# A change to a kernel

A Trainium2 kernel in Tile. Each change is traced through the code before it is run; then its result is given, and at the end why.

## The inputs

From the reference program:

~~~python
D_MODEL = 1024
BATCH = 1
SEQ = 512
DEPTH = 2
NUM_MIXERS = 4
RMS_EPS = 1e-6
ROPE_THETA = 500000.0
ATTN_BLOCK = 128
SSM_D_INNER = 2 * D_MODEL
SSM_HEAD_DIM = 64
SSM_N_HEADS = SSM_D_INNER // SSM_HEAD_DIM
SSM_D_STATE = 128
SSM_N_GROUPS = 8
SSM_CONV = 4
SSM_CHUNK = 128
SSM_BC_DIM = SSM_N_GROUPS * SSM_D_STATE
SSM_CONV_DIM = SSM_D_INNER + 2 * SSM_BC_DIM
SSM_IN_COLS = SSM_D_INNER + SSM_CONV_DIM + SSM_N_HEADS
SSM_DT_MIN = 0.001
SSM_DT_MAX = 0.1
MLA_N_HEADS = 16
MLA_Q_LORA = 3 * D_MODEL // 8
MLA_KV_LORA = D_MODEL // 4
MLA_NOPE_DIM = 128
MLA_ROPE_DIM = 64
MLA_V_DIM = 128
MLA_QK_DIM = MLA_NOPE_DIM + MLA_ROPE_DIM
MLA_WIDTH = MLA_N_HEADS * MLA_V_DIM
MLA_IN_COLS = MLA_Q_LORA + MLA_KV_LORA + MLA_ROPE_DIM + MLA_WIDTH
FOX_N_HEADS = 16
FOX_HEAD_DIM = 128
FOX_WIDTH = FOX_N_HEADS * FOX_HEAD_DIM
FOX_IN_COLS = 3 * FOX_WIDTH + FOX_N_HEADS + FOX_WIDTH
FOX_F_BIAS_MEAN = 3.0
DIL_CONFIGS = ((128, 1), (512, 4), (2048, 16))
DIL_N_HEADS = 8
~~~

The reference program's inputs, by name, type and shape:

~~~text
x: float32 [1, 512, 1024]
norm_w: float32 [2, 1024]
final_norm_w: float32 [1024]
ssm_in_w: float32 [1, 1024, 6176]
ssm_conv_w: float32 [1, 4, 4096]
ssm_conv_b: float32 [1, 4096]
ssm_dt_bias: float32 [1, 32]
ssm_A_log: float32 [1, 32]
ssm_D: float32 [1, 32]
ssm_norm_w: float32 [1, 2048]
ssm_out_w: float32 [1, 2048, 1024]
mla_in_w: float32 [1, 1024, 2752]
mla_q_norm_w: float32 [1, 384]
mla_kv_norm_w: float32 [1, 256]
mla_uq_w: float32 [1, 384, 3072]
mla_ukv_w: float32 [1, 256, 4096]
mla_out_w: float32 [1, 2048, 1024]
fox_in_w: float32 [0, 1024, 8208]
fox_f_bias: float32 [0, 16]
fox_out_w: float32 [0, 2048, 1024]
dil_in_w: float32 [0, 1024, 10240]
dil_out_w: float32 [0, 1024, 1024]
~~~

## The kernel

This version passes the check below. Parts that the changes do not touch are left out, as marked.

~~~python
import functools
import itertools
from contextlib import ExitStack
import numpy as np
import concourse.bass as bass
import concourse.tile as tile
from concourse import mybir
F32 = mybir.dt.float32
F32R = mybir.dt.float32r
AF = mybir.ActivationFunctionType
ALU = mybir.AluOpType
P = 128
T = 512
D = 1024
KD = D // P
NCH = T // P
EPS = 1e-6
NG = 8
NH = 32
MH = 16
QL, KVL = 384, 256
# ... lines 22 to 25 left out
K_N = 2048
U_IN, U_OUT0, U_M1, U_MZ, U_OUT1 = 0, 48, 64, 70, 86
S0P = (13.82, 14.2, 15.4, 15.6, 17.62)
SU = (0.64, 1.42)
P0 = (6.0, 6.8, 11.91, 15.25, 17.25, 24.88, 34.5)
P1 = (1.0, 2.4, 3.8, 12.0, 18.2)
# ... lines 32 to 46 stand in the diff
        self.st = net.st.pop(g)
        tri = lambda ap: ap.rearrange("p (c h) -> p c h", c=NCH)
        self.dt, self.dend, self.dtot = tri(net.dt[:]), tri(net.dend), tri(net.dtot)
        self.xw = self.wk.tile([P, 3, 4, 64], F32, tag="xw", name=net.nm("xw"), bufs=1)
        self.xdt = []
    def cb(self):
        nc, net, wk, v = self.nc, self.net, self.wk, self.nc.vector
        B, C = self.st["B"], self.st["C"]
        ch = lambda ap: ap.rearrange("p (c s) -> p c s", c=NCH)
        pb = net.ssd_aux()
        for c in range(3):
            s = slice(c * P, (c + 1) * P)
            nc.tensor.transpose(pb[:, s], B[:, s], net.ident)
        self.BT = wk.tile([P, 3 * P], F32, tag="BT", name=net.nm("BT"), bufs=1)
        nc.scalar.copy(self.BT[:], pb[:, :3 * P])
        pc = net.ssd_aux()
        for c in range(NCH):
# ... lines 64 to 66 left out
        v.tensor_tensor(ch(cb[:]), ch(pc[:]), net.triu[:, None, :].to_broadcast([P, NCH, P]), op=ALU.mult)
        for L in self.L:
            v.tensor_tensor(L[:], L[:], cb[:], op=ALU.mult)
    def x(self, j):
        nc, net, wk, v = self.nc, self.net, self.wk, self.nc.vector
        x = self.st[f"x{j}"]
        px = net.ssd_aux()
        for c in range(NCH):
# ... lines 75 to 77 left out
        xp = wk.tile([P, NCH, 2, 64], F32, tag="xdt", name=net.nm("xdt"), bufs=2)
        v.tensor_tensor(xp[:], px[:].rearrange("p (c h d) -> p c h d", c=NCH, h=2),
                        self.dt[:, :, h0:h0 + 2].unsqueeze(3).to_broadcast([P, NCH, 2, 64]), op=ALU.mult)
        v.tensor_tensor(self.xw[:, :, 2 * j:2 * j + 2, :], xp[:, :3],
                        self.dend[:, :3, h0:h0 + 2].unsqueeze(3).to_broadcast([P, 3, 2, 64]), op=ALU.mult)
        self.xdt.append(xp)
    def states(self):
        nc, net, wk, v = self.nc, self.net, self.wk, self.nc.vector
        ps = [net.ssd_aux(), net.ssd_aux()]
# ... lines 87 to 91 left out
        for c in range(3):
# ... lines 93 to 95 left out
            else:
                d = self.dtot[:, c, 4 * self.g:4 * self.g + 4].unsqueeze(2).to_broadcast([P, 4, 64])
                v.tensor_tensor(s[:], self.S[-1][:], d, op=ALU.mult)
                v.tensor_tensor(flat(s[:]), pp[c], flat(s[:]), op=ALU.add)
            self.S.append(s)
    def y(self):
        nc, net, wk, v, g = self.nc, self.net, self.wk, self.nc.vector, self.g
        C = self.st["C"]
        yds, yos, Es = [], [], []
        for j in range(2):
            E = wk.tile([P, T], F32, tag="E", name=net.nm("E"), bufs=2)
            h0 = 4 * g + 2 * j
            nc.sync.dma_start(E[:64, :], net.ea_d[h0:h0 + 1, :].to_broadcast([64, T]))
            nc.sync.dma_start(E[64:, :], net.ea_d[h0 + 1:h0 + 2, :].to_broadcast([64, T]))
            Es.append(E)
        for j in range(2):
            yo = net.ssd_aux()
            for c in range(1, NCH):
# ... lines 114 to 117 left out
        for j in range(2):
            yd = net.ps.tile([P, T], F32, tag="yd", name=net.nm("yd"), bufs=2)
            for c in range(NCH):
# ... lines 121 to 125 left out
        for j in range(2):
            E, yo, yd = Es[j], yos[j], yds[j]
            y = net.o16.tile([P, T], F32, tag="o", name=net.nm("y"))
            v.tensor_tensor(E[:, P:], yo[:, P:], E[:, P:], op=ALU.mult)
            d = net.cols[:, C_D + 2 * g + j:C_D + 2 * g + j + 1]
            v.scalar_tensor_tensor(y[:], self.st[f"x{j}"][:], d, yd[:], op0=ALU.mult, op1=ALU.add)
            v.tensor_tensor(y[:, P:], y[:, P:], E[:, P:], op=ALU.add)
            v.tensor_tensor(y[:], y[:], self.st[f"z{j}"][:], op=ALU.mult)
            self.ys.append(y)
class Net:
    def __init__(self, ctx, tc, t):
        self.ctx, self.tc, self.nc, self.t = ctx, tc, tc.nc, t
        self.n = 0
    def nm(self, s):
        self.n += 1
        return f"{s}_{self.n}"
    def build(self):
# ... lines 143 to 146 left out
        self.whi = pool("whi", 3)
        self.wlo = pool("wlo", 3)
        self.act = pool("act", 8)
        self.o16 = pool("o16", 16)
# ... lines 151 to 155 left out
        self.cols = const.tile([P, C_N], F32, name="cols")
        self.ident = const.tile([P, P], F32, name="ident")[:]
        self.rows = const.tile([P, 2 * NH], F32, name="rows")
        self.phase, self.group, self.before, self.head = "", [], [], None
        self.wqueue = nc.sync
        self.wq = []
# ... lines 162 to 167 stand in the diff
        for i in range(16):
            self.wq.append(("w", U_OUT0 + i))
        for i in range(6):
            self.wq.append(("w", U_M1 + i))
        self.wq += [("w", U_MZ + i) for i in range(3)] + [("ua", 0), ("w", U_MZ + 3), ("ub", 0), ("uc", 0), ("w", U_MZ + 4)]
        out = [("w", U_OUT1 + i) for i in range(16)]
        for h in range(14):
            j = h // 2 + 1
            self.wq += [("ua", j)] if h % 2 == 0 else [("ub", j), ("uc", j)]
            if h < 11:
                self.wq.append(("w", U_MZ + 5 + h))
            self.wq += [out.pop(0) for _ in range({11: 1, 12: 1, 13: 2}.get(h, 0))]
        self.wq += out
        with tc.tile_pool(name="ps_s", bufs=1, space=bass.MemoryType.PSUM) as ps, \
                tc.tile_pool(name="ssm", bufs=2) as wk:
            self.ps, self.wk = ps, wk
            self.ssm()
        with tc.tile_pool(name="ps_m", bufs=1, space=bass.MemoryType.PSUM, reuse_waits="tile") as ps, \
                tc.tile_pool(name="mla", bufs=2, reuse_waits="tile") as wk:
# ... lines 187 to 202 stand in the diff
        return i
    def S(self, out, in_, **k):
        if self.phase != "S":
            self.before = self.group
            self.phase, self.group = "S", []
        i = self.nc.scalar.activation(out, in_, AF.Silu, **k)
        self.link(i, self.before)
        self.group.append(i)
        return i
    def sched(self, feed, pieces=()):
        pieces = sorted(pieces, key=lambda p: p[0])
# ... lines 214 to 233 stand in the diff
        raw = self.wraw.tile([P, n], F32, tag="raw", name=self.nm("raw"))
        self.wqueue.dma_start(raw[:], self.t[kind][idx])
        return raw
    def split_weight(self, raw, cuts=()):
        nc = self.nc
        n = raw.shape[1]
        hi = self.whi.tile([P, n], F32R, tag="hi", name=self.nm("whi"))
# ... lines 241 to 247 stand in the diff
        return self.ps.tile([P, n], F32, tag="mm", name=self.nm("mm"), bufs=3)
    def passes(self, w, xh, xl, ks, base=0):
        hi, lo = w
        seq = []
        for k in range(ks):
            c = slice(base + k * P, base + (k + 1) * P)
            seq += [(hi[:, c], xh[k][:]), (hi[:, c], xl[k][:]), (lo[:, c], xh[k][:])]
        return seq
    def gemm(self, ps, w, xh, xl, ks, base=0):
        seq = self.passes(w, xh, xl, ks, base)
        for i, (a, b) in enumerate(seq):
            self.nc.tensor.matmul(ps, a, b, start=i == 0, stop=i == len(seq) - 1)
            if i % 6 == 5 and i < len(seq) - 1:
                yield 6 * 0.216
    def gemm2(self, ps, ws, xh, xl, ks):
        seqs = [self.passes(w, xh, xl, ks) for w in ws]
        for k in range(ks):
            for p, seq in zip(ps, seqs):
                for i in range(3 * k, 3 * k + 3):
                    self.nc.tensor.matmul(p, seq[i][0], seq[i][1], start=i == 0, stop=i == 3 * ks - 1)
# ... lines 268 to 274 stand in the diff
        lo = pool.tile([P, n], F32R, tag=tagp + "l", name=self.nm(tagp + "l"))
        nc.scalar.copy(hi[:], src)
        nc.vector.tensor_tensor(lo[:], src, hi[:].bitcast(F32), op=ALU.subtract)
        return hi, lo
    def rstd_of(self, pssum, n, pool=None, tags=("r0", "rt", "rr")):
# ... lines 280 to 283 left out
        self.E(r0[:], pssum, AF.Ln, scale=1.0 / n)
        self.E(r0[:], r0[:], AF.Exp, scale=-0.5)
        nc.vector.scalar_tensor_tensor(t[:], pssum, -0.5 / n, r0[:], op0=ALU.mult, op1=ALU.mult)
        nc.vector.tensor_tensor(t[:], t[:], r0[:], op=ALU.mult)
        nc.vector.scalar_tensor_tensor(r[:], t[:], 1.5, r0[:], op0=ALU.add, op1=ALU.mult)
        return r
    def eps_of(self, n):
        nc = self.nc
        if n not in self.epst:
            e = self.const.tile([P, 1], F32, name=f"eps{n}")
            nc.vector.memset(e[:], EPS * n / P)
# ... lines 295 to 297 left out
    def sumsq(self, tiles, n, pstag, pool=None, tags=("r0", "rt", "rr"), after=None):
        nc = self.nc
        acc = None
        for x in tiles:
# ... lines 302 to 305 left out
            if acc is None:
                acc = self.nrm.tile([P, T], F32, tag="sqa", name=self.nm("sqa"))
                nc.vector.tensor_scalar(acc[:], sq[:], self.eps_of(n), None, op0=ALU.add)
            else:
                nc.vector.tensor_tensor(acc[:], acc[:], sq[:], op=ALU.add)
        pool = pool or self.nrm
        hi = pool.tile([P, T], F32R, tag=tags[0], name=self.nm("sqh"))
        lo = pool.tile([P, T], F32R, tag=tags[1], name=self.nm("sql"))
        nc.scalar.copy(hi[:], acc[:])
        nc.vector.tensor_tensor(lo[:], acc[:], hi[:].bitcast(F32), op=ALU.subtract)
        ps = self.ps.tile([P, T], F32, tag=pstag, name=self.nm("pssq"), bufs=self.bufs[pstag])
        nc.tensor.matmul(ps[:], self.onesr[:], hi[:], start=True, stop=False)
        nc.tensor.matmul(ps[:], self.onesr[:], lo[:], start=False, stop=True)
        return ps[:]
    def ssm(self):
        tc, nc, t, wk = self.tc, self.nc, self.t, self.wk
        self.epst = {}
        self.st = {}
        self.bufs = {"aux": 3, "yd": 2, "mm": 3}
# ... lines 325 to 330 left out
        self.phase, self.group = "E", [self.head]
        raws = [self.wraw.tile([P, D], F32, tag="raw", name=self.nm("raw")) for _ in range(2)]
        self.wload = 2
        for k in range(KD):
# ... lines 335 to 337 left out
            if k % 2 == 0:
                s = slice(k * P, (k + 2) * P)
                for i, raw in enumerate(raws):
                    nc.sync.dma_start(raw[:, s], t["w"][i, :, s])
# ... lines 342 to 352 left out
        ws = [self.split_weight(raw, (256, 512, 768)) for raw in raws]
        for k in range(KD):
            a = self.o16.tile([P, T], F32R, tag="o", name=self.nm("vh"))
            b = self.o16.tile([P, T], F32R, tag="o", name=self.nm("vl"))
            last = nc.scalar.activation(a[:], self.xs[k][:], AF.Copy, scale=nw[:, k:k + 1])
            if k % 2 == 0:
                for w in ws:
                    next(w)
            nc.vector.scalar_tensor_tensor(b[:], self.xs[k][:], nw[:, k:k + 1], a[:].bitcast(F32), op0=ALU.mult,
                                           op1=ALU.subtract)
# ... lines 363 to 369 stand in the diff
        def norm0():
            pss = self.sumsq([x[:] for x in self.xs], D, "aux", after=last)
            box.append(self.rstd_of(pss, D))
        dt = self.ssm_dt(wdt, aux, vh, vl, lambda: box[0])
        step = lambda: next(dt, None)
        self.sched(self.ssm_in(0, None, None, (vh, vl, lambda: box[0] if box else None, 6)),
                   list(zip(S0P, (step, norm0, step, self.flush, step))))
        r = box[0]
        uh, ul = [], []
        def scaled():
            k = len(uh)
            u = wk.tile([P, T], F32, tag="u", name=self.nm("u"), bufs=3)
            nc.vector.scalar_tensor_tensor(u[:], self.xs[k][:], col(C_NW0 + k), r[:], op0=ALU.mult, op1=ALU.mult)
            a, b = self.split(u[:], "a", self.act)
# ... lines 384 to 387 left out
        for g in range(NG):
            ys, q = [], []
            pieces = [] if g == 0 else [(GN, late)]
            if g == 0:
                begin = lambda: q.append(SSD(self, 0, self.lexp(0), ys))
                pieces += [(SU[0] + SU[1] * k, scaled) for k in range(KD)]
                pieces += [(P0[0], step), (P0[1], step), (P0[1] + 0.1, begin)]
                at = P0[2:]
            else:
                q.append(SSD(self, g, self.lexp(g), ys))
                at = P1
            pieces += [(at[0], lambda: q[0].cb()), (at[1], lambda: q[0].x(0)), (at[2], lambda: q[0].x(1)),
                       (at[3], lambda: q[0].states()), (at[4], lambda: q[0].y())]
            if g + 1 < NG:
                mid = (vh, vl, lambda: r, MID) if g == 0 else (uh, ul, None, 0)
                self.sched(self.ssm_in(g + 1, uh, ul, mid), pieces)
                self.silus(g + 1)
                late = functools.partial(lambda g, ys: gn.extend(self.gnorm(g, ys)), g, ys)
            else:
                self.part = []
                pieces.append((G7, lambda: gn.extend(self.gnorm(g, ys))))
                self.sched(self.out_half(gn, 0, U_OUT0, [t["x"][k] for k in range(KD)]), pieces)
        self.run(self.out_half(gn, 1, U_OUT0, None))
        self.h = self.part
    def out_half(self, o, half, base, resid):
        nc = self.nc
        hs, ls = [], []
        for k in range(8):
            a, b = self.split(o[8 * half + k][:], "a", self.act)
            hs.append(a)
            ls.append(b)
        def add(m, ps):
            if half == 0:
# ... lines 421 to 424 left out
            nc.vector.tensor_tensor(r[:], ps[:], r[:], op=ALU.add)
        for m in range(KD - 2):
            w = self.weight("w", base + 8 * half + m)
            ps = self.mm()
            yield from self.gemm(ps[:], w, hs, ls, 8)
            add(m, ps)
            yield 6 * 0.216
        ws = [self.weight("w", base + 8 * half + m) for m in (KD - 2, KD - 1)]
        ps = [self.mm(), self.mm()]
        yield from self.gemm2([p[:] for p in ps], ws, hs, ls, 8)
        for i in range(2):
            add(KD - 2 + i, ps[i])
    def ssm_dt(self, wdt, aux, vh, vl, r):
        nc, wk, t = self.nc, self.wk, self.t
        w4 = wk.tile([P, KD, 4, NH], F32R, name="w4", bufs=1)
        for i in (0, 2):
            nc.scalar.copy(w4[:, :, i, :], wdt[:])
            nc.vector.tensor_tensor(w4[:, :, i + 1, :], wdt[:], w4[:, :, i, :].bitcast(F32), op=ALU.subtract)
        ps = aux()
# ... lines 444 to 450 left out
        nc.vector.tensor_tensor(d0[:], ps[:], r()[:], op=ALU.mult)
        yield
        pt = aux()
        for c in range(NCH):
            nc.tensor.transpose(pt[:, c * P:(c + 1) * P], d0[:, c * P:(c + 1) * P], self.ident)
        d1 = wk.tile([P, NCH, 4, NH], F32, name="d1", tag="u", bufs=3)
        nc.scalar.copy(d1[:].rearrange("p c a h -> p (c a h)"), pt[:])
        v = nc.vector
        sh = [P, NCH, NH]
        z = small("dz")
        z3 = z[:].rearrange("p (c h) -> p c h", c=NCH)
        v.tensor_tensor(z3, d1[:, :, 0, :], d1[:, :, 1, :], op=ALU.add)
        v.tensor_tensor(z3, z3, self.rows[:, None, 0:NH].to_broadcast(sh), op=ALU.add)
# ... lines 464 to 468 left out
        self.E(e[:], e[:], AF.Exp, scale=-1.0)
        v.tensor_scalar(y[:], e[:], 2.0, None, op0=ALU.add)
        v.reciprocal(y[:], y[:])
        v.tensor_tensor(y[:], y[:], e[:], op=ALU.mult)
        v.tensor_tensor(e[:], y[:], y[:], op=ALU.mult)
        v.tensor_scalar(q[:], e[:], 2.0 / 15, None, op0=ALU.mult)
        for n in (13, 11, 9, 7, 5, 3):
            v.scalar_tensor_tensor(q[:], q[:], 2.0 / n, e[:], op0=ALU.add, op1=ALU.mult)
        v.scalar_tensor_tensor(q[:], q[:], 2.0, y[:], op0=ALU.add, op1=ALU.mult)
        v.scalar_tensor_tensor(dt[:], z[:], 0.0, q[:], op0=ALU.max, op1=ALU.add)
        self.dt = dt
        nea = small("nea", NH)
        self.E(nea[:], self.rows[:, NH:2 * NH], AF.Exp)
        a4 = wk.tile([P, NCH, 4, NH], F32, name="a4", tag="u", bufs=3)
        v.scalar_tensor_tensor(a4[:, :, 0, :], dt[:].rearrange("p (c h) -> p c h", c=NCH), -1.0,
                               nea[:, None, :].to_broadcast(sh), op0=ALU.mult, op1=ALU.mult)
        v.tensor_copy(a4[:, :, 1:, :], a4[:, :, 0:1, :].to_broadcast([P, NCH, 3, NH]))
        a = small("da")
        v.tensor_copy(a[:].rearrange("p (c h) -> p c h", c=NCH), a4[:, :, 0, :])
        yield
        pa = aux()
        for c in range(NCH):
# ... lines 491 to 494 left out
        nc.scalar.copy(acT[:], pa[:])
        self.E(eac[:], acT[:], AF.Exp)
# ... lines 497 to 502 left out
        for c in range(NCH):
            nc.tensor.transpose(pq[:, c * P:(c + 1) * P], acT[:, c * P:(c + 1) * P], self.ident)
        self.ac = small("ac")
        v.tensor_copy(self.ac[:].rearrange("p (c h) -> p c h", c=NCH),
                      pq[:].rearrange("p (c a h) -> p c a h", c=NCH, a=4)[:, :, 0, :])
        pd = aux()
        nc.tensor.matmul(pd[:, 0:P], self.slow, a[:], start=True, stop=True)
        nc.tensor.matmul(pd[:, P:2 * P], self.ones, a[:], start=True, stop=True)
        de = small("dec", 2 * P)
        self.E(de[:], pd[:, :2 * P], AF.Exp)
        self.dend = de[:, :P]
        self.dtot = de[:, P:]
    def ssm_in(self, g, uh, ul, early):
        nc, wk = self.nc, self.wk
        col = lambda i: self.cols[:, i:i + 1]
        out, wait = {}, self.wait
        for i, (name, ct) in enumerate((("B", 16 + g), ("C", 24 + g), ("x0", 2 * g), ("x1", 2 * g + 1),
# ... lines 520 to 535 left out
            wait.append(functools.partial(self.ssm_evac, g, i, name, ct, ps, r, out))
# ... lines 537 to 540 left out
        self.st[g] = out
    def flush(self, n=8):
        while self.wait and n:
            self.wait.pop(0)()
            n -= 1
    def ssm_evac(self, g, i, name, ct, ps, r, out):
        nc, wk = self.nc, self.wk
# ... lines 548 to 550 left out
        src = ps
        if r is not None:
            src = o if i >= 4 else wk.tile([P, T], F32, tag="u", name=self.nm("raw"), bufs=3)
            nc.vector.tensor_tensor(src[:], ps[:], r()[:], op=ALU.mult)
        if i < 4:
            nc.scalar.activation(o[:], src[:], AF.Identity, bias=col(C_CB + ct), scale=col(C_CW + 4 * ct + 3))
            for d in (1, 2, 3):
                nc.vector.scalar_tensor_tensor(o[:, d:], src[:, :T - d], col(C_CW + 4 * ct + 3 - d),
                                               o[:, d:], op0=ALU.mult, op1=ALU.add)
        elif r is None:
            nc.scalar.copy(o[:], ps[:])
    def silus(self, g):
        for n in ("B", "C", "x0", "x1", "z0", "z1"):
            o = self.st[g][n]
            self.S(o[:], o[:])
    def lexp(self, g):
        nc, wk, v = self.nc, self.wk, self.nc.vector
        ac3 = self.ac[:].rearrange("p (c h) -> p c h", c=NCH)
        Ls = []
        for h in range(4):
            hh = 4 * g + h
            L = wk.tile([P, T], F32, tag="L", name=self.nm("L"), bufs=4)
            nc.sync.dma_start(L[:], self.ac_d[hh:hh + 1, :].to_broadcast([P, T]))
            on_act = h < LA[g > 1]
            for c in range(NCH):
                s = slice(c * P, (c + 1) * P)
                if on_act:
                    nc.scalar.activation(L[:, s], L[:, s], AF.Relu, bias=ac3[:, c, hh:hh + 1], scale=-1.0)
                else:
                    v.tensor_scalar(L[:, s], L[:, s], ac3[:, c, hh:hh + 1], 0.0, op0=ALU.subtract, op1=ALU.min)
            self.E(L[:], L[:], AF.Exp, scale=-1.0 if on_act else 1.0)
            Ls.append(L)
        return Ls
    def gnorm(self, g, ys):
        pss = self.sumsq([y[:] for y in ys], 256, "aux")
        r = self.rstd_of(pss, 256)
        for j, y in enumerate(ys):
            self.nc.vector.scalar_tensor_tensor(y[:], y[:], self.cols[:, C_SNW + 2 * g + j:C_SNW + 2 * g + j + 1], r[:],
                                                op0=ALU.mult, op1=ALU.mult)
        return ys
    def bank(self, name):
        return self.ps.tile([P, T], F32, tag="b", name=self.nm(name), bufs=8)
    def mla(self):
        tc, nc, t, wk = self.tc, self.nc, self.t, self.wk
        v = nc.vector
        self.bufs = {"b": 8}
# ... lines 597 to 601 left out
        hd = self.dram.tile([NCH, P, D], F32, name="hd")
        turned = hd[:].rearrange("c (j a) d -> a (c j) d", a=32)
        vh, vl = [], []
        for k in range(KD):
            h = self.h[k]
            a = self.act.tile([P, T], F32R, tag="ah", name=self.nm("vh"))
            b = self.act.tile([P, T], F32R, tag="al", name=self.nm("vl"))
            nc.scalar.activation(a[:], h[:], AF.Copy, scale=col(C_NW1 + k))
            v.scalar_tensor_tensor(b[:], h[:], col(C_NW1 + k), a[:].bitcast(F32), op0=ALU.mult, op1=ALU.subtract)
            vh.append(a)
            vl.append(b)
        cq = []
        pend = []
        for i in range(6):
            w = self.weight("w", U_M1 + i)
            ps = self.bank("mm")
            self.run(self.gemm(ps[:], w, vh, vl, KD))
# ... lines 619 to 621 left out
            if i >= 2:
                for k in (2 * i - 4, 2 * i - 3):
                    ht = wk.tile([P, T], F32, tag="ph", name=self.nm("ht"))
                    v.transpose(ht[:], self.h[k][:])
                    for b in range(4):
                        m = slice(32 * b, 32 * b + 32)
                        nc.sync.dma_start(turned[:, :, k * P + 32 * b:k * P + 32 * b + 32],
                                          ht[m, :].rearrange("a (j b) -> a j b", b=32))
            pend.append(ps)
            while pend and i >= NU:
# ... lines 632 to 649 stand in the diff
            yield from self.gemm(ps[:], w, vh, vl, KD)
            z = self.o16.tile([P, T], F32, tag="o", name=self.nm("z"))
            v.tensor_tensor(z[:], ps[:], r1[:], op=ALU.mult)
            zt.append(z)
            yield 8 * 0.216
# ... lines 655 to 665 stand in the diff
            ps = self.bank("mm")
# ... lines 667 to 699 stand in the diff
            for half in range(2):
                ps = self.bank("mm")
                for c2 in range(2):
                    c = 2 * half + c2
                    s = slice(c * P, (c + 1) * P)
                    seq = []
                    for k in range(2):
                        wc = slice(k * 256, k * 256 + 256)
                        seq += [(kh[k][:, s], wh[:, wc]), (kh[k][:, s], wl[:, wc]), (kl[k][:, s], wh[:, wc])]
                    for i, (a, b) in enumerate(seq):
                        nc.tensor.matmul(ps[:, c2 * 256:(c2 + 1) * 256], a, b, start=i == 0, stop=i == 5)
# ... lines 711 to 722 stand in the diff
            s = slice(b * P, (b + 1) * P)
            ps = self.bank("s")
            if b:
                seq = [(qa, kk[:, 0]), (qa, kk[:, 1]), (qb, kk[:, 0]), (r, k1), (r, k2)]
                for k, (x, y) in enumerate(seq):
# ... lines 728 to 732 left out
                nc.tensor.matmul(both, r[:, s], k12[:, :, :P], start=False, stop=True)
            p = self.res.tile([P, n], F32, tag="res", name=self.nm("p"))
            st = wk.tile([P, 4], F32, tag="st", name=self.nm("st"), bufs=8)
            mask = self.mask[:, T - n:]
            if b == 0:
# ... lines 738 to 756 stand in the diff
                    g = ("sqa", "r0", "rt", "sq")[kb]
                    pl = self.nrm.tile([P, T], F32R, tag=g, name=self.nm("pl"), bufs=SQ if g == "sq" else 1)
                else:
                    pl = wk.tile([P, n], F32R, tag=f"pl{kb}", name=self.nm("pl"), bufs=1)
                pl = pl[:, :n]
                nc.sync.dma_start(pl.bitcast(F32), pd[h % 2][kb * P:(kb + 1) * P, kb * P:])
                back[h, kb] = pl
        def turn(h, kb):
            n = T - kb * P
# ... lines 766 to 779 stand in the diff
            for k, (x, y) in enumerate(seq):
                nc.tensor.matmul(po[:, kb * P:], x, y, start=kb == 0 and k == 0, stop=kb == NCH - 1 and k == 2)
            if kb == NCH - 1:
                v.tensor_tensor(zt[h][:], po[:], zt[h][:], op=ALU.mult)
        def chain(*gs):
            for g in gs:
                yield from g
        self.hh = []
        def out0():
            yield from self.out_tok(zt, 0, hd)
        def norm(tiles, n, cw):
            at = (wk, ("qh", "ql", "s2"))
            pss = self.sumsq([x[:] for x in tiles], n, "b", *at)
            r = self.rstd_of(pss, n, *at)
            hs, ls = [], []
            for i, x in enumerate(tiles):
                v.scalar_tensor_tensor(x[:], x[:], col(cw + i), r[:], op0=ALU.mult, op1=ALU.mult)
                a = wk.tile([P, T], F32R, tag="ch", name=self.nm("ch"), bufs=5)
                b = wk.tile([P, T], F32R, tag="cl", name=self.nm("cl"), bufs=5)
                nc.scalar.copy(a[:], x[:])
                v.tensor_tensor(b[:], x[:], a[:].bitcast(F32), op=ALU.subtract)
                hs.append(a)
                ls.append(b)
            return hs, ls
        def steps(h):
            return [functools.partial(score, h, b) for b in range(NCH)] + [functools.partial(fetch, h)]
        outg = out0()
        self.run(zgemm(0))
        qh, ql = norm(cq[:3], QL, C_QW)
# ... lines 809 to 815 stand in the diff
        nc.scalar.copy(k1[lo, :], kr[lo, :])
        nc.scalar.copy(k2[hi, :], kr[hi, :])
        v.tensor_tensor(k2[lo, :], kr[lo, :], k1[lo, :].bitcast(F32), op=ALU.subtract)
        v.tensor_tensor(k1[hi, :], kr[hi, :], k2[hi, :].bitcast(F32), op=ALU.subtract)
        fa = front_a(0)
        self.run(itertools.islice(fa, 4))
# ... lines 822 to 879 stand in the diff
            r = self.hh[c][n]
            v.tensor_tensor(r[:, a:b], ps[:, a:b], r[:, a:b], op=ALU.add)
            if half == 0:
                return
            st = ss[c]
            sq = self.nrm.tile([P, T], F32, tag="sq", name=self.nm("sqt"), bufs=SQ)
# ... lines 886 to 892 stand in the diff
                x, sm = st[:, m:m + 1], st[:, 1:2]
                self.E(st[:, 4:5], x, AF.Ln, bias=sm)
                self.E(st[:, 5:6], st[:, 4:5], AF.Exp, scale=-0.5)
                v.tensor_scalar(st[:, 6:7], x, sm, -0.5, op0=ALU.add, op1=ALU.mult)
            v.tensor_tensor(r[:, a:b], r[:, a:b], self.fw[n][:, a:b], op=ALU.mult)
            if n == 1 and b == T:
                v.scalar_tensor_tensor(st[:, 7:8], st[:, 5:6], st[:, 6:7], st[:, 5:6], op0=ALU.mult, op1=ALU.mult)
                v.scalar_tensor_tensor(st[:, 8:9], st[:, 7:8], 1.5, st[:, 5:6], op0=ALU.add, op1=ALU.mult)
                r0, r1 = self.hh[c]
                nc.scalar.activation(r0[:], r0[:], AF.Copy, scale=st[:, 8:9])
                nc.sync.dma_start(t["out"][c, :, 0:T], r0[:])
                v.tensor_scalar(r1[:], r1[:], st[:, 8:9], None, op0=ALU.mult)
                nc.scalar.dma_start(t["out"][c, :, T:D], r1[:])
        for n in range(2):
            last = half == 1 and n == 1
            cuts = [(c, 0, T) for c in range(NCH)]
            if last:
                cuts[-1:] = [(NCH - 1, 0, T // 2), (NCH - 1, T // 2, T)]
            ps = [self.bank("ot") for _ in cuts]
# ... lines 912 to 924 stand in the diff
                    step(q, c, w2, n, (4, 5), False, False, a, b)
                    step(q, c, w3, n, (6, 7), False, True, a, b)
                    done(q, c, n, a, b)
                    yield 2.6
def hybrid_ssd_mla_kernel(tc, t):
    with ExitStack() as ctx, tc.manual_schedule(engines={mybir.EngineType.PE}):
# ... lines 931 to 945 left out
def _layout(x, norm_w, final_norm_w, ssm_in_w, ssm_conv_w, ssm_conv_b, ssm_dt_bias, ssm_A_log, ssm_D,
            ssm_norm_w, ssm_out_w, mla_in_w, mla_q_norm_w, mla_kv_norm_w, mla_uq_w, mla_ukv_w, mla_out_w, **_):
# ... lines 948 to 957 left out
    rope = mi[:, 640:704]
    m1 = tiles(np.concatenate([mi[:, :640], rope, rope], 1))
# ... lines 960 to 982 left out
def kernel(**inputs):
# ... lines 984 to 990 left out
    t["out"] = nc.dram_tensor("out_0_dram", (NCH, P, D), F32, kind="ExternalOutput").ap()
# ... lines 992 to 995 left out
~~~

## The check

Each version is built for the chip and then run in the instruction-level simulator with its race detector on. The run must end, and the outputs must be finite and agree with the reference within bounds. A version can fail by a data race, a semaphore race, a deadlock, NaN or inf, wrong values, a read of memory that it has not written, or a refusal by the build. The simulator fills memory that was never written with NaN and refuses most reads of bytes that still belong to an earlier tile. Tile gives a tile its slot at its first write; tiles of one tag take their slots in the order in which the code first writes them, while other ready work may be reordered; a deadlock over slots is found when the kernel is built. The race detector takes semaphore waits and drains, with what follows from them, as order. Queue order serves between TensorE's matmuls and transposes, except in the row-tile case below; on another engine it does not order a compute instruction's write after an earlier compute instruction's read, whatever the distance. It also counts as data races, when nothing orders them, two engines on one PSUM bank and 32-partition quadrant, reads included; two matmuls from different row tiles of one tiling mode into one bank and quadrant; and two Pool instructions in which different Q7 cores both read or both write the same 16 partitions, the cores being counted from each operand's start partition. A wait on an engine's compute instruction covers its earlier compute instructions. Most reads of SBUF or PSUM bytes last written under another tensor's name are refused, padding included.

## Change 1, to the kernel above

~~~diff
--- before.py
+++ after.py
@@ -32,15 +32,23 @@
 GN = 16.84
 G7 = 33.0
 SF = (0.6, 1.0, 2.0, 3.2, 8.0)
-SC = (0.0, 0.1, 0.18, 0.28, 0.5)
-TU = (0.02, 0.08, 0.38, 0.55)
+SC = (0.0, 0.1, 0.18, 0.28, 0.55)
+TU = (0.2, 0.36, 0.52, 0.7)
 PR = (0.4, 0.56, 0.72, 0.94)
+ZS = 0.44
 KO = (3, 4, 5, 8, 10)
 MID = 4
 NU = 1
 LA = (3, 1)
-OA = 8
+OA = 2
 SQ = 2
+class Later:
+    def __init__(self, fn, lag):
+        self.fn, self.lag, self.done = fn, lag, False
+    def now(self):
+        if not self.done:
+            self.done = True
+            self.fn()
 class SSD:
     def __init__(self, net, g, L, ys):
         self.net, self.nc, self.wk, self.g, self.L, self.ys = net, net.nc, net.wk, g, L, ys
@@ -162,6 +170,7 @@
         self.wpos = self.wload = 0
         self.wraws = []
         self.wready = {}
+        self.later, self.wlater, self.cuts = [], [], {}
         for g in range(NG):
             for i in range(6):
                 self.wq.append(("w", U_IN + 6 * g + i))
@@ -187,16 +196,32 @@
             self.ps, self.wk = ps, wk
             with tc.manual_schedule(engines={mybir.EngineType.SP}):
                 self.mla()
-    LOOK = 1
+    lagging = False
+    def defer(self, fn, lag=1):
+        e = Later(fn, lag)
+        if self.lagging:
+            self.later.append(e)
+        else:
+            e.now()
+        return e
+    def tick(self):
+        for e in list(self.later):
+            e.lag -= 1
+            if e.lag <= 0:
+                e.now()
+        self.later = [e for e in self.later if not e.done]
+    look = 1
     def link(self, ins, others):
-        for o in others:
+        for o in () if self.lagging else others:
             self.tc.add_manual_dep(ins.ins, o.ins.name, mybir.DependencyInfo(
                 mybir.DependencyClass.NoSync, mybir.DependencyReason.DATA), reason="table order")
-    def E(self, out, in_, func, **k):
+    def table(self):
         if self.phase != "E":
             pre = self.nc.scalar.preload_act_table_set("natural_log_exp_and_others")
             self.link(pre, self.group)
             self.phase, self.group, self.head = "E", [pre], pre
+    def E(self, out, in_, func, **k):
+        self.table()
         i = self.nc.scalar.activation(out, in_, func, **k)
         self.link(i, [self.head])
         self.group.append(i)
@@ -214,20 +239,26 @@
         done = 0.0
         for cost in feed:
             done += cost
+            self.tick()
             while pieces and pieces[0][0] <= done:
                 pieces.pop(0)[1]()
         for _, fn in pieces:
             fn()
     def weight(self, kind, idx):
         key = (kind, idx)
-        self.prefetch(self.wq.index(key) + 1 + self.LOOK)
-        return self.wready.pop(key)
+        self.prefetch(self.wq.index(key) + 1 + self.look)
+        w, e = self.wready.pop(key)
+        e.now()
+        return w
     def prefetch(self, want):
+        while self.wlater:
+            self.wlater.pop(0).now()
         while self.wload < min(want + 1, len(self.wq)):
             self.wraws.append(self.load_weight(*self.wq[self.wload]))
             self.wload += 1
         while self.wpos < min(want, len(self.wq)):
-            self.wready[self.wq[self.wpos]] = list(self.split_weight(self.wraws.pop(0)))[-1]
+            w = list(self.split_weight(self.wraws.pop(0)))[-1]
+            self.wready[self.wq[self.wpos]] = w, self.wlater[-1]
             self.wpos += 1
     def load_weight(self, kind, idx):
         n = {"w": 1024, "ua": 1024, "ub": 640, "uc": 512}[kind]
@@ -241,7 +272,8 @@
         lo = self.wlo.tile([P, n], F32R, tag="lo", name=self.nm("wlo"))
         for a, b in zip((0, *cuts), (*cuts, n)):
             nc.scalar.copy(hi[:, a:b], raw[:, a:b])
-            nc.vector.tensor_tensor(lo[:, a:b], raw[:, a:b], hi[:, a:b].bitcast(F32), op=ALU.subtract)
+            self.wlater.append(self.defer(functools.partial(
+                nc.vector.tensor_tensor, lo[:, a:b], raw[:, a:b], hi[:, a:b].bitcast(F32), op=ALU.subtract)))
             yield
         yield hi, lo
     def mm(self, n=T):
@@ -268,7 +300,7 @@
             yield 6 * 0.216
     def run(self, g):
         for _ in g:
-            pass
+            self.tick()
     def split(self, src, tagp, pool, n=T, tag=None):
         nc = self.nc
         hi = pool.tile([P, n], F32R, tag=tagp + "h", name=self.nm(tagp + "h"))
@@ -363,7 +395,7 @@
             vh.append(a)
             vl.append(b)
         for i, w in enumerate(ws):
-            self.wready[self.wq[i]] = next(w)
+            self.wready[self.wq[i]] = next(w), self.wlater[-1]
         self.wpos = 2
         self.ssd_aux = aux
         box, self.wait = [], []
@@ -632,18 +664,24 @@
                 o = self.o16.tile([P, T], F32, tag="o", name=self.nm("cq"))
                 v.tensor_tensor(o[:], pend.pop(0)[:], r1[:], op=ALU.mult)
                 cq.append(o)
-        def rope(raw):
+        def swap(raw):
             sw = wk.tile([P, T], F32, tag="rsw", name=self.nm("rsw"), bufs=1)
             for i in range(4):
                 j = i ^ 1
                 nc.gpsimd.dma_start(sw[32 * i:32 * i + 32, :], raw[32 * j:32 * j + 32, :])
+            return sw
+        def rope(raw, sw):
             v.tensor_tensor(raw[:], raw[:], self.cosT, op=ALU.mult)
             v.tensor_tensor(sw[:], sw[:], self.sinT, op=ALU.mult)
             v.tensor_tensor(raw[:], raw[:], sw[:], op=ALU.add)
             return raw
         lo, hi = slice(0, 64), slice(64, 128)
         zt = []
-        F = [{} for _ in range(8)]
+        F = [{"w": []} for _ in range(8)]
+        def settle(f):
+            for e in f["w"]:
+                e.now()
+            f["w"] = []
         def zgemm(i):
             w = self.weight("w", U_MZ + i)
             ps = self.bank("mm")
@@ -655,11 +693,19 @@
         def zsilu(m):
             for i in range(4 * m, 4 * m + 4):
                 self.S(zt[i][:], zt[i][:])
+            if m:
+                self.table()
         def ksplit(src):
             k = wk.tile([P, 2, T], F32R, tag="k", name=self.nm("k"))
             nc.scalar.copy(k[:, 0], src)
-            v.tensor_tensor(k[:, 1], src, k[:, 0].bitcast(F32), op=ALU.subtract)
-            return k
+            return k, self.defer(functools.partial(
+                v.tensor_tensor, k[:, 1], src, k[:, 0].bitcast(F32), op=ALU.subtract))
+        def qsplit(src):
+            a = wk.tile([P, T], F32R, tag="qh", name=self.nm("qh"))
+            b = wk.tile([P, T], F32R, tag="ql", name=self.nm("ql"))
+            nc.scalar.copy(a[:], src)
+            return (a, b), self.defer(functools.partial(
+                v.tensor_tensor, b[:], src, a[:].bitcast(F32), op=ALU.subtract))
         def front_a(j):
             f = F[j]
             w = self.weight("ua", j)
@@ -667,33 +713,43 @@
             yield from self.gemm(ps[:], w, qh, ql, 3)
             raw = wk.tile([P, T], F32, tag="rraw", name=self.nm("rraw"), bufs=1)
             nc.scalar.copy(raw[:], ps[:])
-            rot = rope(raw)
-            s1 = wk.tile([P, T], F32R, tag="s1", name=self.nm("s1"), bufs=1)
-            s2 = wk.tile([P, T], F32R, tag="s2", name=self.nm("s2"), bufs=2)
-            nc.scalar.copy(s1[lo, :], rot[lo, :])
-            nc.scalar.copy(s2[hi, :], rot[hi, :])
-            v.tensor_tensor(s1[hi, :], rot[lo, :], s1[lo, :].bitcast(F32), op=ALU.subtract)
-            v.tensor_tensor(s2[lo, :], rot[hi, :], s2[hi, :].bitcast(F32), op=ALU.subtract)
-            f["r", 0], f["r", 1] = s1, s2
+            sw = swap(raw)
             yield 0.2
             ps = self.bank("mm")
             yield from self.gemm(ps[:], w, qh, ql, 3, 384)
-            f["q", 0] = self.split(ps[:], "q", wk)
+            f["q", 0], e = qsplit(ps[:])
+            f["w"].append(e)
             yield 0.2
             ps = self.bank("mm")
             yield from self.gemm(ps[:], w, kh, kl, 2, 768)
-            f["k", 0] = ksplit(ps[:])
+            f["k", 0], e = ksplit(ps[:])
+            f["w"].append(e)
+            rot = rope(raw, sw)
+            s1 = wk.tile([P, T], F32R, tag="s1", name=self.nm("s1"), bufs=1)
+            s2 = wk.tile([P, T], F32R, tag="s2", name=self.nm("s2"), bufs=2)
+            f["r", 0], f["r", 1] = s1, s2
+            def casts():
+                nc.scalar.copy(s1[lo, :], rot[lo, :])
+                nc.scalar.copy(s2[hi, :], rot[hi, :])
+            def rests():
+                ea.now()
+                v.tensor_tensor(s1[hi, :], rot[lo, :], s1[lo, :].bitcast(F32), op=ALU.subtract)
+                v.tensor_tensor(s2[lo, :], rot[hi, :], s2[hi, :].bitcast(F32), op=ALU.subtract)
+            ea = self.defer(casts, 1)
+            f["w"].append(self.defer(rests, 2))
             yield 1.3
         def front_b(j):
             f = F[j]
             w = self.weight("ub", j)
             ps = self.bank("mm")
             yield from self.gemm(ps[:], w, qh, ql, 3)
-            f["q", 1] = self.split(ps[:], "q", wk)
+            f["q", 1], e = qsplit(ps[:])
+            f["w"].append(e)
             yield 0.2
             ps = self.bank("mm")
             yield from self.gemm(ps[:], w, kh, kl, 2, 384)
-            f["k", 1] = ksplit(ps[:])
+            f["k", 1], e = ksplit(ps[:])
+            f["w"].append(e)
             yield 1.3
             wh, wl = self.weight("uc", j)
             f["v"] = []
@@ -711,12 +767,14 @@
                 va = wk.tile([P, T], F32R, tag="va", name=self.nm("va"), bufs=3)
                 vb = wk.tile([P, T], F32R, tag="vb", name=self.nm("vb"), bufs=3)
                 nc.scalar.copy(va[:], ps[:])
-                v.tensor_tensor(vb[:], ps[:], va[:].bitcast(F32), op=ALU.subtract)
+                f["w"].append(self.defer(functools.partial(
+                    v.tensor_tensor, vb[:], ps[:], va[:].bitcast(F32), op=ALU.subtract)))
                 f["v"].append((va, vb))
                 yield 1.3
         pd = [self.dram.tile([T, T], F32, name=f"pd{i}") for i in range(2)]
         def score(h, b):
             f, i = F[h // 2], h % 2
+            settle(f)
             (qa, qb), kk = f["q", i], f["k", i]
             r = f["r", i]
             n = P * (b + 1)
@@ -738,19 +796,26 @@
                 v.tensor_tensor(p[:], ps[:, P:2 * P], mask, op=ALU.add)
                 mask = p[:]
             v.tensor_tensor_reduce(p[:], ps[:, :n], mask, -SCALE, 3.0e38, ALU.add, ALU.min, st[:, 0:1])
-            self.E(p[:], p[:], AF.Exp, scale=-1.0, bias=st[:, 0:1], accum_out=st[:, 1:2])
-            v.reciprocal(st[:, 2:3], st[:, 1:2])
-            v.tensor_scalar(p[:], p[:], st[:, 2:3], None, op0=ALU.mult)
-            pb = wk.tile([P, T], F32, tag="pb", name=self.nm("pb"))
-            v.transpose(pb[:, :n], p[:])
-            turned = pd[h % 2][:].rearrange("(j a) q -> a j q", a=32)
-            for i in range(4):
-                q = b * P + 32 * i
-                nc.sync.dma_start(turned[:, :n // 32, q:q + 32],
-                                  pb[32 * i:32 * i + 32, :n].rearrange("a (j q) -> a j q", q=32))
+            p_exp = self.defer(functools.partial(
+                self.E, p[:], p[:], AF.Exp, scale=-1.0, bias=st[:, 0:1], accum_out=st[:, 1:2]))
+            def finish():
+                p_exp.now()
+                v.reciprocal(st[:, 2:3], st[:, 1:2])
+                v.tensor_scalar(p[:], p[:], st[:, 2:3], None, op0=ALU.mult)
+                pb = wk.tile([P, T], F32, tag="pb", name=self.nm("pb"))
+                v.transpose(pb[:, :n], p[:])
+                turned = pd[h % 2][:].rearrange("(j a) q -> a j q", a=32)
+                for i in range(4):
+                    q = b * P + 32 * i
+                    nc.sync.dma_start(turned[:, :n // 32, q:q + 32],
+                                      pb[32 * i:32 * i + 32, :n].rearrange("a (j q) -> a j q", q=32))
+            ends.append(self.defer(finish, 2))
+        ends = []
         parts, acc = [[] for _ in range(MH)], {}
         back = {}
         def fetch(h):
+            while ends:
+                ends.pop(0).now()
             for kb in range(NCH):
                 n = T - kb * P
                 if h % 2:
@@ -766,14 +831,17 @@
             pl = back[h, kb]
             ph = wk.tile([P, T], F32R, tag="ph", name=self.nm("ph"))
             nc.scalar.copy(ph[:, :n], pl.bitcast(F32))
-            v.tensor_tensor(pl, pl.bitcast(F32), ph[:, :n].bitcast(F32), op=ALU.subtract)
-            parts[h].append((ph, pl))
+            e = self.defer(functools.partial(
+                v.tensor_tensor, pl, pl.bitcast(F32), ph[:, :n].bitcast(F32), op=ALU.subtract))
+            parts[h].append((ph, pl, e))
         def product(h, kb):
             f, i, n = F[h // 2], h % 2, T - kb * P
             if kb == 0:
                 acc[h] = self.bank("po")
             po = acc[h]
-            ph, pl = parts[h][kb]
+            settle(f)
+            ph, pl, e = parts[h][kb]
+            e.now()
             va, vb = f["v"][kb // 2]
             s = slice((kb % 2) * 256 + i * P, (kb % 2) * 256 + (i + 1) * P)
             seq = [(va[:, s], ph[:, :n]), (vb[:, s], ph[:, :n]), (va[:, s], pl[:, :n])]
@@ -809,7 +877,7 @@
         self.run(zgemm(1))
         kh, kl = norm(cq[3:5], KVL, C_KW)
         self.run(zgemm(2))
-        kr = rope(cq[5])
+        kr = rope(cq[5], swap(cq[5]))
         k12 = wk.tile([P, 2, T], F32R, name="k12", bufs=1)
         k1, k2 = k12[:, 0], k12[:, 1]
         lo, hi = slice(0, 64), slice(64, 128)
@@ -822,58 +890,63 @@
         self.run(zgemm(3))
         zsilu(0)
         self.run(fa)
-        self.sched(chain(front_b(0), zgemm(4)), list(zip(SF, steps(0))))
-        for h in range(MH):
-            if h and h % 4 == 0:
-                zsilu(h // 4)
-            feed, cost = [], 0.0
-            j = h // 2 + 1
-            if h < 14:
-                feed.append(front_a(j) if h % 2 == 0 else front_b(j))
-                cost += 5.2 if h % 2 == 0 else 5.9
-            if h < 11:
-                feed.append(zgemm(5 + h))
-                cost += 5.2
-            if h >= 11:
-                k = KO[h - 11]
-                feed.append(itertools.islice(outg, k))
-                cost += 1.3 * k
-            at = SC if h + 1 < MH else ()
-            pieces = [(x * cost, fn) for x, fn in zip(at, steps(h + 1))]
-            pieces += [(x * cost, functools.partial(turn, h, b)) for b, x in enumerate(TU)]
-            pieces += [(x * cost, functools.partial(product, h, b)) for b, x in enumerate(PR)]
-            self.sched(chain(*feed), pieces)
-        self.run(outg)
-        self.run(self.out_tok(zt, 1, None))
+        E = mybir.EngineType
+        with self.tc.manual_schedule(engines={E.SP, E.DVE, E.Activation, E.Pool}):
+            self.lagging, self.look = True, 2
+            self.sched(chain(front_b(0), zgemm(4)), list(zip(SF, steps(0))))
+            for h in range(MH):
+                feed, cost = [], 0.0
+                j = h // 2 + 1
+                if h < 14:
+                    feed.append(front_a(j) if h % 2 == 0 else front_b(j))
+                    cost += 5.2 if h % 2 == 0 else 5.9
+                if h < 11:
+                    feed.append(zgemm(5 + h))
+                    cost += 5.2
+                if h >= 11:
+                    k = KO[h - 11]
+                    feed.append(itertools.islice(outg, k))
+                    cost += 1.3 * k
+                at = SC if h + 1 < MH else ()
+                pieces = [(x * cost, fn) for x, fn in zip(at, steps(h + 1))]
+                pieces += [(x * cost, functools.partial(turn, h, b)) for b, x in enumerate(TU)]
+                pieces += [(x * cost, functools.partial(product, h, b)) for b, x in enumerate(PR)]
+                if h and h % 4 == 0:
+                    pieces.append((ZS * cost, functools.partial(zsilu, h // 4)))
+                if h == 10:
+                    pieces.append((0.8 * cost, functools.partial(self.cut, zt, 0, 4)))
+                self.sched(chain(*feed), pieces)
+            self.run(outg)
+            self.run(self.out_tok(zt, 1, None))
+    def cut(self, o, half, n):
+        done = self.cuts.setdefault(half, [])
+        while len(done) < min(n, 8):
+            src = o[8 * half + len(done)][:]
+            a = self.act.tile([P, T], F32R, tag="ah", name=self.nm("ah"))
+            b = self.act.tile([P, T], F32R, tag="al", name=self.nm("al"))
+            self.nc.scalar.copy(a[:], src)
+            done.append((a, b, self.defer(functools.partial(
+                self.nc.vector.tensor_tensor, b[:], src, a[:].bitcast(F32), op=ALU.subtract))))
     def out_tok(self, o, half, hd):
         nc, wk, v, t = self.nc, self.wk, self.nc.vector, self.t
-        hs, ls = [], []
-        def ready(n):
-            while len(hs) < min(n, 8):
-                a, b = self.split(o[8 * half + len(hs)][:], "a", self.act)
-                hs.append(a)
-                ls.append(b)
-        ready(OA)
-        if half == 0:
-            for c in range(NCH):
-                r = [self.o16.tile([P, T], F32, tag="o", name=self.nm("hr")) for _ in range(2)]
-                for n in range(2):
-                    nc.sync.dma_start(r[n][:], hd[c, :, n * T:(n + 1) * T])
-                self.hh.append(r)
-        else:
+        self.cut(o, half, OA)
+        hl = self.cuts[half]
+        if half:
             self.fw = [wk.tile([P, T], F32, tag=g, name=self.nm("fw"), bufs=1) for g in ("rraw", "rsw")]
             for n in range(2):
                 nc.sync.dma_start(self.fw[n][:], t["fw"][:, n * T:(n + 1) * T])
             ss = [wk.tile([P, 16], F32, name=f"ss{c}", bufs=1) for c in range(NCH)]
-            e = wk.tile([P, 1], F32, name="epsd", bufs=1)
-            v.memset(e[:], EPS)
+            ed = wk.tile([P, 1], F32, name="epsd", bufs=1)
+            v.memset(ed[:], EPS)
         def step(ps, c, w, n, ks, start, stop, a=0, b=T):
             hi, lo = w
             s = slice(c * P, (c + 1) * P)
             seq = []
             for q, k in enumerate(ks):
                 m = slice(q * T + a, q * T + b)
-                seq += [(hs[k][:, s], hi[:, m]), (ls[k][:, s], hi[:, m]), (hs[k][:, s], lo[:, m])]
+                x, y, e = hl[k]
+                e.now()
+                seq += [(x[:, s], hi[:, m]), (y[:, s], hi[:, m]), (x[:, s], lo[:, m])]
             for i, (x, y) in enumerate(seq):
                 nc.tensor.matmul(ps[:, a:b], x, y, start=start and i == 0, stop=stop and i == 5)
         def done(ps, c, n, a=0, b=T):
@@ -886,7 +959,7 @@
             m = 2 * n + (a > 0)
             nc.scalar.activation(sq[:, a:b], r[:, a:b], AF.Square, scale=D ** -0.5, accum_out=st[:, m:m + 1])
             if n == 0:
-                v.tensor_tensor(st[:, 1:2], st[:, 0:1], e[:], op=ALU.add)
+                v.tensor_tensor(st[:, 1:2], st[:, 0:1], ed[:], op=ALU.add)
             elif b < T:
                 v.tensor_tensor(st[:, 1:2], st[:, 1:2], st[:, m:m + 1], op=ALU.add)
             else:
@@ -912,13 +985,23 @@
             base = U_OUT1 + 8 * half + 4 * n
             for u in range(2 if last else 4):
                 w = self.weight("w", base + u)
-                ready(2 * u + 2 + OA)
+                self.cut(o, half, 2 * u + 2 + OA)
+                if half == 0 and n == 0 and u == 2:
+                    for _, _, e in hl:
+                        e.now()
+                    for c in range(NCH):
+                        r = [self.o16.tile([P, T], F32, tag="o", name=self.nm("hr")) for _ in range(2)]
+                        for m in range(2):
+                            nc.sync.dma_start(r[m][:], hd[c, :, m * T:(m + 1) * T])
+                        self.hh.append(r)
                 for q, (c, a, b) in zip(ps, cuts):
                     step(q, c, w, n, (2 * u, 2 * u + 1), u == 0, u == 3, a, b)
                     if b == T:
                         yield 1.3
                     if u == 3:
                         done(q, c, n)
+                if half == 0 and n == 1:
+                    self.cut(o, 1, 2 * u + 2)
             if last:
                 w2, w3 = self.weight("w", base + 2), self.weight("w", base + 3)
                 for q, (c, a, b) in zip(ps, cuts):
~~~

### Trace

1. The hunks in order.
   - Constants: SC, TU and ZS=0.44 move piece times; OA=2 sets how many parts `out_tok` cuts ahead. Class `Later` holds a postponed call.
   - Net: `later`, `wlater`, `cuts`, `defer`, `tick`; `LOOK = 1` becomes `look = 1`; `link` adds no edges while lagging; `table()` is split out of `E`.
   - `sched` and `run` call `tick`. `weight` and `prefetch` carry the postponed `lo` subtraction. Touches whi and wlo, tags "hi" and "lo", 3 slots each.
   - `swap` and `rope` are split (tag rsw, bufs 1); `settle`; `ksplit` and `qsplit` postpone the rest part (tags k, qh, ql).
   - `front_a`, `front_b`: postponed writes of s1, s2, ql, k[:,1], vb.
   - `score`, `fetch`, `turn`, `product`: exp, finish and pl subtraction postponed.
   - Main loop: manual schedule on SP, DVE, Activation, Pool; `self.lagging, self.look = True, 2`; zsilu and cut become pieces.
   - `cut` and `out_tok`: act tags ah and al, hd loads moved to u == 2, the variable that holds `epsd` renamed.

2. Postponed rests: is any read before it is written? `score` starts with `settle(f)`, covering ql, k, s1/s2 and vb, and `rests` begins with `ea.now()`. `product` calls `settle(f)` and `e.now()`. `weight` calls `e.now()` on the entry kept from `self.wlater[-1]`. In lag mode `split_weight` has no cuts, so that entry is the whole `lo`. In the first use, with three cuts, lagging is False, so every part ran at once. `step` calls `e.now()` per k. `fetch` drains `ends` before the reads of pd. The producing call precedes the reading call in each case, so Tile records the dependency. Closed.

3. Act slots: 8 each of ah and al. `cut(zt, 0, 4)` at h=10 makes 4; `out_tok` asks for 2, then 2u+4, at most 8. In n=1, `cut(o, 1, 2*u+2)` runs after all four c of u, so half-0 parts 2u and 2u+1 have had their last matmul emitted. Slots return in order. Closed.

4. hr tiles take o16 slots at u == 2, after `for _, _, e in hl: e.now()`. At u == 2 the cut has made all 8 parts, so the last readers of zt[0..7] as sources are emitted first. Eight slots are freed for eight hr tiles. Closed.

5. Weight slots under `look = 2`. `self.prefetch(self.wq.index(key) + 1 + self.look)` splits indices up to idx+2, so the asked weight and two more are held: 3 tiles in `pool("whi", 3)`. This fits if every earlier weight has had its last matmul emitted before `weight` is called. Ordinary trips (`ub`, `uc`, `zgemm`) finish one weight before the next is asked for. First trip: `ub0` holds ub0, uc0, MZ4, and ua0 was finished by `self.run(fa)`. That fits. A middle trip, h=4: ua3, MZ9, ub3; fits.

6. The end of `out_tok`: `w2, w3 = self.weight("w", base + 2), self.weight("w", base + 3)` with base+3 = U_OUT1+15, the last of wq. Nothing further is split; at most 13, 14, 15 are held. Closed.

7. Trips that cut `outg` mid-weight: does one weight stay open? wq near the end: h=11 gives ub6, uc6, out0; h=12 gives ua7, out1; h=13 gives ub7, uc7, out2, out3. At h=11, k = KO[0] = 3, so `islice(outg, 3)` takes three yields. `out_tok` yields 1.3 per c, so c=0, 1, 2 of out0 are emitted and c=3 is not. `weight(out0)` has split out0, ua7 and out1: three hi slots.

8. h=12: `front_a(7)` opens with `weight("ua", 7)`, which now wants up to ua7+2 = ub7. With out0 still owing c=3, the tiles are out0, ua7, out1, ub7: four in three slots. With the former LOOK of 1 the call stopped at out1, which is three. So the ACT `nc.scalar.copy(hi...)` of ub7 must wait for a slot.

9. Can a slot come free? Activation is now in code order, so everything later on ACT stands behind that copy. The candidates are:
   - out1: not read until after out0 c=3.
   - out0: its c=3 matmuls are emitted only when `outg` resumes after `front_a(7)`.
   - ua7: read by the three gemms of `front_a(7)`.

10. What stands on PE before out0 c=3? cost = 5.2 + 1.3*4 = 10.4. `front_a` yields reach 1.296, 1.496, 2.792, 2.992 and 4.292. `product(12, 0)` is at 0.4*10.4 = 4.16, so it is emitted at 4.292, before `outg` resumes. It reads `ph`, written by `nc.scalar.copy(ph[:, :n], ...)` in `turn(12, 0)` at 0.2*10.4 = 2.08, emitted at 2.792. That copy is behind ub7's hi copy on ACT. So PE cannot reach out0 c=3, and out0's slot cannot come free.

11. Can ua7's slot come free instead, before `product(12, 0)`? This needs its third gemm to run. The ub7 `lo` subtraction goes to DVE at the first tick (lag 1), before the score pieces, and it reads ub7's hi; DVE is in code order too, so DVE stops there. From then on no "b" bank is evacuated by ACT or DVE. Banks are 8; out0's three `ot` banks are held (the fourth is not yet written). Five remain: gemm1, score(13,0) and score(13,1) at 1.296, gemm2, score(13,2) at 2.792 (0.18*10.4 = 1.87). score(13,3), at 0.28*10.4 = 2.91, comes at 2.992 and needs a ninth bank before gemm3 is emitted. PE stops there, so ua7's last readers never run. Any bank still in use from h=11 only makes this earlier.

12. Would release within a bank or another route help? gemm1's bank needs the ACT `raw` copy and the score banks need the DVE `tensor_tensor_reduce`, all behind the stalled instructions. PE was already manual, so its order cannot be changed around the stall. The cycle is: ACT copy of ub7 hi waits for a hi slot, the slot waits for PE matmuls, PE waits for banks or `ph`, and those wait for ACT and DVE.

13. Other places: `table()` after `zsilu(m)` keeps ACT table order in code order, consistent with `link` doing nothing. GpSimd sees the SBUF DMAs in `swap`, with rsw's earlier reader emitted before. Partition-offset outputs in `rests` are unchanged. No SBUF growth appears.

14. Weighing: the read-before-write and act-slot suspicions close. The hi-slot count at h=12 (four tiles, three slots, all engines in code order) follows on every schedule, and the build finds such a slot deadlock before any simulation. The forecast is a deadlock over the "hi" slots when `weight("ua", 7)` prefetches ub7 while out0 is still open.

Verdict before the run: it deadlocks (chance of passing: 7 in 100).

### Result

The version deadlocked.

~~~text
DeadlockException: Deadlock detected!
Tile whi_1433_7065 (needed by I-7067, InstTensorCopy from kernel.py::274) is waiting for a slot of tag 'hi' of pool 'whi' (bufs=3); all of that tag's slots are held by whi_1384_6858, whi_1407_6947, whi_1429_7027.
Tile s_1453_7148 (needed by I-7149, InstMatmult from kernel.py::786) is waiting for a slot of tag 'b' of pool 'ps_m' (bufs=8); all of that tag's slots are held by mm_1435_7068, mm_1444_7105, ot_1424_7021, ot_1425_7022, ot_1426_7023, s_1436_7076, s_1439_7084, s_1447_7128.
If the tiles on a line above must be live at the same time, raise bufs= for their tag or give some of them another tag.
  line 1075, in kernel: with tile.TileContext(nc) as tc:
~~~

## Trying a fix

Steps 7 to 11 found this: I-7067 casts ub7, while whi_1384_6858, whi_1407_6947 and whi_1429_7027 are out0, ua7 and out1; s_1453_7148 is score(13,3). `KO` leaves a weight open at both h=12 and h=13. Closing each inside its trip retains `look = 2` and costs no memory.

~~~diff
--- before.py
+++ after.py
@@ -37,5 +37,5 @@
 PR = (0.4, 0.56, 0.72, 0.94)
 ZS = 0.44
-KO = (3, 4, 5, 8, 10)
+KO = (4, 4, 4, 8, 10)
 MID = 4
 NU = 1
~~~

Cumulative yields 4, 8, 12 close out0, out1, out2, so each prefetch holds three weights. At h=13 five yields made 0.36 * 12.4 = 4.46 place turn(13,1) behind the second `va` copy, which waits for product(13,1); four give 3.996, before 4.096. Four ot banks, one po and one working bank fit eight. From h=14 the yields are unchanged. Data races or left-out pool sizes remain the risk, which is moderate. Chance of passing: 80 in 100.

The patched version passed the check.

The pass confirms that with four `outg` yields in each of h=11, 12 and 13, `look = 2` fits three `hi` slots. It does not show the forecast's second wait at h=13, on `va`, because no run tested `KO[2]` alone. The patch cures the fault for the check, was not run on a chip, and gives up only the old cut points: twelve yields still precede h=14. A fourth slot in `whi` and `wlo` would be another place, untested for space, and it would not touch the wait on `va`.

## Why change 1 failed

Under manual order on every engine, a copy that waits for a slot also holds back all later work of its engine. So a prefetch of the asked weight and two more fits `pool("whi", 3)` only if no earlier weight still owes matmuls, or if PE can reach the last matmuls of that open weight or of the asked one without any work that stands behind the waiting copy; at h=12 it could not. The rule comes from the pool's size and the build's message. Before the change, `LOOK = 1` left one slot for the open weight.

On a chip. The build stops while the instructions are being ordered, so no program exists and nothing reaches a chip.

The trace in hindsight. Steps 7 to 11 decided it and hold; the build stopped where they said.

Step 5 cleared the ordinary trips, and step 7 took up the suspended generator, but only between h=11 and h=12. With `KO = (3, 4, 5, 8, 10)` seven yields are out after h=12, so out1 also owes c=3 when h=13 asks for ub7, and ub7, uc7 and out2 would need three more slots.

The trace did not count the three `va` slots against the trip costs. At h=13 the old cost is 5.9 + 1.3*5 = 12.4, which puts turn(13,1) at 4.464, after the 4.096 yield and so behind the second `va` copy. At 11.1 it falls at 3.996.

The failing build could not test the closures in steps 2 to 4 and 6. The patched version passed with those lines unchanged.

To carry over. When a weight prefetch is made one deeper under manual engine order, count the pool's slots at each place where a generator is suspended partway through using a weight, and include that open weight in the count.
